# A change to a kernel

A Trainium2 kernel in raw Bass. Each change is traced through the code before it is run; then its result is given, and at the end why.

## The inputs

From the reference program:

~~~python
D_MODEL = 1024
BATCH = 1
SEQ = 1024
DEPTH = 1
DEC_BATCH = 1
DEC_SEQ = 64
PAST_LEN = 128
CHUNK = 64
SB_HEADS = 8
SB_HEAD_DIM = 128
SB_WIDTH = SB_HEADS * SB_HEAD_DIM
Q_BLOCK = 128
HG_HEADS = 8
HG_KEY_DIM = 128
HG_VAL_DIM = 128
HG_KEY_WIDTH = HG_HEADS * HG_KEY_DIM
HG_VAL_WIDTH = HG_HEADS * HG_VAL_DIM
HG_BLOCK = CHUNK // 4
LB_FLOOR = 1e-30
N_EXPERTS = 64
TOP_K = 8
N_GROUPS = 8
TOPK_GROUPS = 4
D_EXPERT = 256
D_SHARED = 256
ROUTE_SCALE = 2.5
EXPERT_BLOCK = 128
NEG_BIG = -1e9
ALPHA = (2 * DEPTH) ** 0.25
BETA = (8 * DEPTH) ** -0.25
LN_EPS = 1e-5
RMS_EPS = 1e-6
IN_SPLITS = (SB_WIDTH, SB_WIDTH, SB_WIDTH, HG_KEY_WIDTH, HG_KEY_WIDTH, HG_VAL_WIDTH, HG_VAL_WIDTH, D_MODEL, D_MODEL)
IN_WIDTH = sum(IN_SPLITS)
kernel_name = "stickbreak_hgrn2_moe_deepnorm_stream"
F32 = jnp.float32
_drawn_inputs = setup_inputs
def setup_inputs(seed: int = 0) -> dict:
    key = jax.random.key(seed)
    ks = jax.random.split(key, 24)
    def nrm(k, shape, scale):
        return jax.random.normal(k, shape, F32) * scale
    col_scale = jnp.asarray(np.concatenate(
        [np.full((s,), BETA if i in (2, 5) else 1.0, np.float32) for i, s in enumerate(IN_SPLITS)]))
    return {
        "x_prompt": nrm(ks[0], (BATCH, SEQ, D_MODEL), 1.0),
        "x_sample": nrm(ks[1], (DEC_BATCH, DEC_SEQ, D_MODEL), 1.0),
        "cache_sb_k": nrm(ks[2], (DEPTH, DEC_BATCH, PAST_LEN, SB_HEADS, SB_HEAD_DIM), 1.0),
        "cache_sb_v": nrm(ks[3], (DEPTH, DEC_BATCH, PAST_LEN, SB_HEADS, SB_HEAD_DIM), BETA),
        "state_hgrn": nrm(ks[4], (DEPTH, DEC_BATCH, HG_HEADS, HG_KEY_DIM, HG_VAL_DIM), 0.5),
        "ln_in_g": 1.0 + nrm(ks[5], (D_MODEL,), 0.02),
        "ln_in_b": nrm(ks[6], (D_MODEL,), 0.02),
        "w_in": nrm(ks[7], (DEPTH, D_MODEL, IN_WIDTH), D_MODEL ** -0.5) * col_scale,
        "w_out": nrm(ks[8], (DEPTH, SB_WIDTH, D_MODEL), SB_WIDTH ** -0.5 * BETA),
        "hg_norm": 1.0 + nrm(ks[9], (DEPTH, HG_VAL_DIM), 0.02),
        "hg_lb_logits": nrm(ks[10], (DEPTH, HG_KEY_WIDTH), 0.1),
        "ln1_g": 1.0 + nrm(ks[11], (DEPTH, D_MODEL), 0.02),
        "ln1_b": nrm(ks[12], (DEPTH, D_MODEL), 0.02),
        "w_router": nrm(ks[13], (DEPTH, D_MODEL, N_EXPERTS), D_MODEL ** -0.5),
        "router_bias": nrm(ks[14], (DEPTH, N_EXPERTS), 0.01),
        "w_exp_gate": nrm(ks[15], (DEPTH, N_EXPERTS, D_MODEL, D_EXPERT), D_MODEL ** -0.5),
        "w_exp_up": nrm(ks[16], (DEPTH, N_EXPERTS, D_MODEL, D_EXPERT), D_MODEL ** -0.5),
        "w_exp_down": nrm(ks[17], (DEPTH, N_EXPERTS, D_EXPERT, D_MODEL), D_EXPERT ** -0.5 * BETA),
        "w_sh_gate": nrm(ks[18], (DEPTH, D_MODEL, D_SHARED), D_MODEL ** -0.5),
        "w_sh_up": nrm(ks[19], (DEPTH, D_MODEL, D_SHARED), D_MODEL ** -0.5),
        "w_sh_down": nrm(ks[20], (DEPTH, D_SHARED, D_MODEL), D_SHARED ** -0.5 * BETA),
        "ln2_g": 1.0 + nrm(ks[21], (DEPTH, D_MODEL), 0.02),
        "ln2_b": nrm(ks[22], (DEPTH, D_MODEL), 0.02),
    }
def setup_inputs(seed=0):
    import zlib
    import numpy as np
    out = dict(_drawn_inputs(seed))
    spreads = {}
    factors = {'cache_sb_k': 3.578, 'state_hgrn': 8.0, 'hg_norm': 3.02, 'ln2_g': 2.749, 'ln2_b': 2.828}
    for name, (base, spread) in spreads.items():
        noise = np.random.default_rng([zlib.crc32(name.encode()), seed]).standard_normal(out[name].shape)
        drawn = base * np.exp(spread * noise) if base else spread * noise
        out[name] = __import__('jax').numpy.asarray(drawn.astype(out[name].dtype))
    for name, factor in factors.items():
        out[name] = (out[name] * factor).astype(out[name].dtype)
    return out
~~~

## The kernel

This version passes the check below. Parts that the changes do not touch are left out, as marked.

~~~python
from contextlib import ExitStack
import concourse.bass as bass
import numpy as np
from concourse import mybir
F32 = mybir.dt.float32
I32 = mybir.dt.int32
U32 = mybir.dt.uint32
F32R = mybir.dt.float32r
ACT = mybir.ActivationFunctionType
ALU = mybir.AluOpType
AX = mybir.AxisListType
P = 128
D = 1024
KT = D // P
SEQ, DEC, PAST = 1024, 64, 128
T = SEQ + DEC
NT = (T + P - 1) // P
HEADS = 8
NE, NGRP, TOPG, TOPK = 64, 8, 4, 8
EPG = NE // NGRP
FE = 256
ROUTE_SCALE = 2.5
NEG_BIG = -1e9
ALPHA = 2.0 ** 0.25
LN_EPS, RMS_EPS = 1e-5, 1e-6
LB_FLOOR = 1e-30
SCALE = P ** -0.5
LN_SHIFT = 50
LN2 = float(np.log(2.0))
# ... lines 30 to 35 stand in the diff
QUAD = 32
GROUPS = CAP // QUAD
DEEP = 3
PLACE_CAP = [next(cap for end, cap in RANK_CAPS if r < end) for r in range(NE)]
LEAST = min(PLACE_CAP)
OVB = max(min(n * -(-(T - LEAST) // P), (T * TOPK - n * (LEAST + 1)) // P + n) for n in range(1, NE + 1)
          if n * (LEAST + 1) <= T * TOPK)
SLOTS = NE * CAP + OVB * P
LEVELS = [1, 2, 4, 8, 16, 32, 64]
NL = len(LEVELS)
CHUNKS = [(0, 368), (368, 368), (736, 352)]
(C_SQ, C_SK, C_SV, C_HQ, C_HF, C_HI, C_HG, C_GS, C_GH) = range(0, 9 * D, D)
def rows(t):
    return P if t < NT - 1 else T - P * (NT - 1)
def absolute(dve, out, x):
    return dve.scalar_tensor_tensor(out=out, in0=x, scalar=-1.0, in1=x, op0=ALU.mult, op1=ALU.max)
class Chain:
    def __init__(self, eng, sem):
        self.eng, self.sem, self.n = eng, sem, 0
    def __call__(self, ins):
        self.n += 1
        ins.then_inc(self.sem, 1)
        self.eng.wait_ge(self.sem, self.n)
class Phase:
    def __init__(self, nc, names, software_dma=()):
# ... lines 61 to 95 left out
def build(nc, a, o):
    ctx = ExitStack()
    with ctx:
        def sb(name, shape, dt=F32):
            return ctx.enter_context(nc.sbuf_tensor(name, shape, dt))
# ... lines 101 to 109 left out
        before = sb("before", [P, P])
# ... lines 111 to 116 left out
        dest_d = dram("dest_d", [P, NT, TOPK], U32)
        picks_d = dram("picks_d", [P, NT, TOPK], U32)
        pairs_d = dram("pairs_d", [P, NT * TOPK * 2], U32)
        step_d, limit_d = dram("step_d", [P, NE]), dram("limit_d", [P, NE])
        def first_experts(stack, suffix):
            return [stack.enter_context(nc.sbuf_tensor(n + suffix, shape, dt)) for n, shape, dt in (
                ("wg", [P, 2, KT, FE], F32), ("wu", [P, 2, KT, FE], F32), ("wd", [P, 2, 2, D], F32), ("xg", [P, 2, GROUPS, D // 4], F32),
                ("tab", [P, NE, 2], U32), ("tabw", [P, NE, 2], F32), ("tb", [NE, CAP, 2], U32), ("tbf", [NE, CAP], F32),
# ... lines 125 to 140 left out
        with Phase(nc, " ".join((SHARED_SEMAPHORES, BRIDGE_SEMAPHORES, EXPERT_SEMAPHORES))) as (block, sems):
# ... lines 142 to 148 left out
            bufs = [wg, wu, wd, xg] + [c2.enter_context(nc.sbuf_tensor(n, shape, F32)) for n, shape in (
                ("sl", [P, 2 * CAP]), ("yo", [P, 2, 2, D]))]
# ... lines 151 to 154 left out
def constants(nc, ident, ones, before):
    with Phase(nc, "set_up") as (block, (set_up,)):
        @block.gpsimd
        def _(pool):
# ... lines 159 to 162 left out
            pool.affine_select(out=before[:, :], in_=before[:, :], compare_op=ALU.is_ge, fill=0.0, base=-1,
                               pattern=[[1, P]], channel_multiplier=-1).then_inc(set_up, 1)
            pool.affine_select(out=ident[:, :], in_=ident[:, :], compare_op=ALU.not_equal, fill=1.0, base=0,
                               pattern=[[-1, P]], channel_multiplier=1).then_inc(set_up, 1)
# ... lines 167 to 178 left out
COLUMNS = {"q": C_SQ, "k": C_SK, "v": C_SV, "hq": C_HQ, "hf": C_HF, "hi": C_HI, "hg": C_HG, "gs": C_GS, "gh": C_GH}
PARTS = [(0, 256), (256, 256), (512, 256), (768, 256), (SEQ, DEC)]
# ... lines 181 to 183 left out
def attention_units():
# ... lines 185 to 189 left out
    out.append((3, NT - 1, SEQ, DEC, 0, True, True, False))
    out.append((3, -1, SEQ, DEC, 0, False, False, True))
    return out
class MixerSteps:
    def __init__(self):
        self.list, self.groups, self.last, self.at = [], [], [], {}
# ... lines 196 to 198 left out
        for h in range(HEADS):
# ... lines 200 to 205 left out
            todo = self.three("hg", h) + self.three("gh", h) + self.three("gs", h)
# ... lines 207 to 225 left out
    def next_head(self, h):
        return sum((self.three(k, h) for k in ("hq", "v", "q", "k", "V", "K")), []) + [("X", h, 0)]
# ... lines 228 to 245 left out
def mixer(nc, a, o, xn_d, st, xT, woh, wol, ps, ident, ones, before, trir, cap, masks, lbc, small, mT_d):
    S = MixerSteps()
# ... lines 248 to 251 left out
    base = 4
# ... lines 253 to 256 left out
    with ExitStack() as c:
        def sb(name, shape, dt=F32):
            return c.enter_context(nc.sbuf_tensor(name, shape, dt))
        w = c.enter_context(Weights(nc, "w_mix"))
        qT, kT, rT, bT, kh, tmp, lsa, hg, gh, gs, oT, osbT = (
            sb(n + "_m", [P, T]) for n in "qT kT rT bT kh tmp lsa hg gh gs oT osbT".split())
# ... lines 263 to 279 left out
        with Phase(nc, "arrived0 arrived1 rounded split mm_done act_read dve_read hn_in ck_in cv_in s_in v_out k_out s_out m_out "
# ... lines 281 to 304 left out
            def destination(kind, h, i):
# ... lines 306 to 308 left out
                if kind == "X":
# ... lines 310 to 313 left out
                return {"q": qT, "k": kT, "v": rT, "hf": bT, "hi": rT, "hg": hg, "gh": gh, "gs": gs, "N": rs}[kind][:, c0:c0 + cw]
            def source(n):
# ... lines 316 to 319 left out
                if kind == "X":
                    return ps[:, bank, 0:P]
                return ps[:, bank, 0:CHUNKS[i][1]]
            def room_for(eng, kind, h, seen):
# ... lines 324 to 332 left out
                if kind == "gs":
                    eng.wait_ge(m_out, 16 * h)
            @block.sync
            def _(sp):
# ... lines 337 to 355 left out
                def cache_keys_in(h):
                    if h:
                        sp.wait_ge(mm_done, S.at["X", h - 1, 0] + 1)
# ... lines 359 to 363 left out
                def merged_out(h):
                    sp.wait_ge(merged, h + 1 if h < HEADS - 1 else HEADS - 1 + len(CHUNKS))
                    sp.dma_start(mT_d[:, h, :], gs[:, :]).then_inc(m_out, 16)
# ... lines 367 to 395 left out
                for g in range(2, NG):
                    load(g)
                    h, i = (g - base) // 9, (g - base) % 9
                    if g >= base and i == 3:
# ... lines 400 to 408 left out
                    if g >= base and i == (5 if h + 1 < HEADS else 4) and h:
                        merged_out(h - 1)
                    if g >= base and i == 6 and h + 1 < HEADS:
# ... lines 412 to 427 left out
            def _(pe):
                def fill(span):
                    for n in range(*span):
# ... lines 431 to 450 left out
                        elif kind == "X":
# ... lines 452 to 461 left out
                def attention(h):
                    u0 = NU * h
                    def scores(n):
# ... lines 465 to 474 left out
                        if j < 0:
                            S.wait_evacuated(pe, read, "X", h, 1)
# ... lines 477 to 523 left out
                    for n in range(NU + 1):
                        if n + LEAD < NU:
                            scores(n + LEAD)
                        fill(S.attn[h][n])
# ... lines 528 to 533 left out
                def hgrn(h):
                    def products(cn):
                        j, c0, m, slot, xo = NT * h + cn, cn * P, rows(cn), cn // 2 % 2, cn % 2 * P
# ... lines 537 to 545 left out
                        for i in SLOT_LEVELS[cn // 2]:
                            xs = x[:, slot, i, xo:xo + m]
# ... lines 548 to 553 left out
                        pe.transpose(ps[:m, KE, 0:P], x[:, slot, NL, xo:xo + m], ident[:, :]).then_inc(ke_done, 1)
# ... lines 555 to 577 left out
                    fill(S.hgrn[h][0])
                    products(0)
                    for cn in range(NT):
                        if cn + 1 < NT:
                            products(cn + 1)
                        fill(S.hgrn[h][cn + 1])
# ... lines 584 to 593 left out
                for t in range(NT):
                    turn(t)
                    if t in (3, 4, 6, 7):
                        n = (3, 4, 6, 7).index(t)
                        fill((n, n + 1))
                fill((4, S.pre[1]))
# ... lines 600 to 602 left out
                fill(S.tail)
            @block.scalar
            def _(act):
                seen = set()
                rounded_next = base
# ... lines 608 to 697 left out
                def hgrn(h):
# ... lines 699 to 717 left out
                    act.activation(eb[:, 0:NT - 1], bT[:, P - 1:SEQ:P], ACT.Exp).then_inc(eb_done, 1)
# ... lines 719 to 725 left out
                    for cn in range(NT):
# ... lines 727 to 731 left out
                        if cn == 5:
# ... lines 733 to 735 left out
                            for kind in ("hg", "gh", "gs"):
# ... lines 737 to 739 left out
                            sigmoid(gs[:, :], gs[:, :])
                            log_set()
                        if cn in (3, 7, 8):
                            b, width = cn // 4 * 512 if cn < 8 else SEQ, DEC if cn == 8 else 512
# ... lines 744 to 791 left out
            def _(dve):
# ... lines 793 to 810 left out
                def last_gates():
                    dve.wait_ge(silu_done, 2 * HEADS)
                    dve.wait_ge(sg_done, 4 * HEADS)
                    dve.tensor_tensor(gs[:, :], gs[:, :], osbT[:, :], ALU.mult).then_inc(g_done, 1)
                    dve.tensor_tensor(gh[:, :], gh[:, :], hg[:, :], ALU.mult).then_inc(g_done, 1)
                def last_merge():
# ... lines 817 to 823 left out
                    for i, (c0, cw) in enumerate(CHUNKS):
# ... lines 825 to 829 left out
                        dve.tensor_tensor(gs[:, part], gs[:, part], gh[:, part], ALU.add).then_inc(merged, 1)
# ... lines 831 to 911 left out
                def hgrn(h):
                    def seg(ap, w_, hw, side):
                        return ap[:, 0:w_].rearrange("p (g u) -> p g u", u=2 * hw)[:, :, side * hw:side * hw + hw]
                    def diffs(p):
# ... lines 916 to 924 left out
                        for i in SLOT_LEVELS[p]:
                            hw = LEVELS[i]
                            mid = b.rearrange("p (g u) -> p g u", u=2 * hw)[:, :, hw - 1:hw].to_broadcast([P, cw // (2 * hw), hw])
# ... lines 928 to 932 left out
                        dve.tensor_tensor(x[:, e0, NL, 0:cw].rearrange("p (g u) -> p g u", u=u),
                                          bs[:, :, u - 1:u].to_broadcast([P, cw // u, u]), bs, ALU.subtract).then_inc(diff_done, 1)
                    def scores(cn):
# ... lines 936 to 945 left out
                        dve.tensor_reduce(aT[:m, j % 2, 0:m], pm[:m, j % 2, 0:s, 0:m].rearrange("p l t -> p t l"), AX.X,
# ... lines 947 to 1054 left out
            def _(pool):
                g = 0
                def split_due(done):
                    nonlocal g
                    while g < NG and (g < 2 or S.last[g - 2] <= done):
# ... lines 1060 to 1062 left out
                        if g < base:
                            pool.tensor_copy(w.high[:, g % 2, :, :], w.raw[:, g % 2, :, :]).then_inc(rounded, 1)
                            pool.wait_ge(rounded, g + 1)
                        else:
                            pool.wait_ge(high_ready, g - base + 1)
                        split_low(pool, w.low[:, g % 2, :, :], w.raw[:, g % 2, :, :], w.high[:, g % 2, :, :]).then_inc(split, 1)
                        g += 1
                def merge(h, i):
# ... lines 1071 to 1082 left out
                    if i == 2:
                        pool.wait_ge(u_raw, 3 * h + 3)
                        pool.tensor_tensor(gs[:, :], gs[:, :], gh[:, :], ALU.add).then_inc(merged, 1)
# ... lines 1086 to 1102 left out
                def hgrn(h):
# ... lines 1104 to 1124 left out
                    for cn in range(NT):
# ... lines 1126 to 1135 left out
                        if cn == 7:
# ... lines 1137 to 1142 left out
                            pool.tensor_tensor(gs[:, :], gs[:, :], osbT[:, :], ALU.mult).then_inc(g_done, 1)
# ... lines 1144 to 1150 left out
                def keep(ap, at, pattern, cm):
                    nonlocal n
                    pool.affine_select(out=ap, in_=ap, compare_op=ALU.is_ge, fill=0.0, base=at, pattern=pattern,
                                       channel_multiplier=cm).then_inc(built, 1)
# ... lines 1155 to 1179 left out
                    attention(h)
                    hgrn(h)
SHARED_SEMAPHORES = "kept yo0 yo1 xi0 xi1 stored0 stored1 y_left y_right x_clear tab_s early_in"
BRIDGE_SEMAPHORES = ("r_in par_in m_in0 m_in1 x_in0 x_in1 m_high m_low mm_done sum_done dve_s var_ready root_ready scaled y_ready t_done h_copied "
                     "r_done s_done chosen_done routed pos_done slot_read dest_done sent filled w_in g_done u_done sl_done h_done d_done pooled "
                     "cnt_done ranked ordered planned tb_in tb_f tbT_done")
EXPERT_SEMAPHORES = ("x_g_in0 x_g_in1 x_g_in2 x_u_in0 x_u_in1 x_u_in2 x_d_in0 x_d_in1 x_dh x_dl x_xt_done x_g_done x_u_done x_s_done x_h_s "
                     "x_h_high x_h_done x_d_done x_y_ready x_w_ready x_st0 x_st1 x_h2_clear x_y_merged x_ahead_in")
def bridge(nc, block, both, sems, a, ps, ident, ones, before, st, woh, wol, mT_d, xn_d, h2_d, ys_d, tok_d, plan_d, gates_d, only_d, dest_d,
           picks_d, pairs_d, step_d, limit_d, place, order, early):
    ewg, ewu, ewd, exg, tab, tabw, tb, tbf, twice, tabq = early
    FILL = SLOTS // P
    with ExitStack() as c:
        def sb(name, shape, dt=F32):
            return c.enter_context(nc.sbuf_tensor(name, shape, dt))
        mT = sb("mTo", [P, 2, HEADS, P])
        mh, ml = (sb(n, [P, 2, HEADS, P], F32R) for n in ("mTh", "mTl"))
        gcol, bcol = sb("gcol1", [P, D]), sb("bcol1", [P, D])
        y = sb("y1", [P, 2, D])
        xT = sb("h2T", [P, KT, T])
        wr, rb = sb("wr", [P, KT, NE]), sb("rb", [P, NE])
        wg, wu, wd = sb("swg", [P, KT, FE]), sb("swu", [P, KT, FE]), sb("swd", [P, 2, D])
        hT, sl, ys = sb("shT", [P, 2, T]), sb("ssl", [P, 2, 368]), sb("ys", [P, 2, D])
        gates, chosen = sb("gates", [P, NT, NE]), sb("chosen", [P, NT, NE])
        picks = sb("picks", [P, NT, TOPK], U32)
# ... lines 1205 to 1213 stand in the diff
        pairs = sb("pairs", [P, NT, TOPK, 2], U32)
        dest = sb("dest", [P, NT, TOPK], U32)
        num = sb("num", [P, 4, NE])
        quad, quarter = xT[:NE, 0, 0:GROUPS * P].rearrange("e (g q s) -> e g q s", g=GROUPS, q=4), sb("quarter", [P, 1])
        numi, rowi, rowf = sb("numi", [P, NE], I32), sb("rowi", [P, 1], I32), sb("rowf", [P, 1])
# ... lines 1219 to 1225 stand in the diff
        tie, key, more, fewer, room, limit = (hot[:, k, :] for k in range(6))
        OB, TB, RB, POS, G, U = (0, 1), 2, 4, 5, 6, 7
        NUM, BASE, STEP, _ = (num[:, k, :] for k in range(4))
        gu = [(f, ci) for ci in range(3) for f in range(2)]
        down = [(t, b) for t in range(NT) for b in range(2)]
        kept, yo0, yo1, xi0, _, stored0, stored1, y_left, y_right, x_clear, tab_s, early_in = both
        (r_in, par_in, m_in0, m_in1, x_in0, x_in1, m_high, m_low, mm_done, sum_done, dve_s, var_ready, root_ready,
         scaled, y_ready, t_done, h_copied, r_done, s_done, chosen_done, routed, pos_done, slot_read, dest_done, sent,
         filled, w_in, g_done, u_done, sl_done, h_done, d_done, pooled, cnt_done, ranked, ordered, planned,
         tb_in, tb_f, tbT_done) = sems
        x_in, m_in, stored, y_out = (x_in0, x_in1), (m_in0, m_in1), (stored0, stored1), (yo0, yo1)
        def cols(b):
            return slice(b * 512, (b + 1) * 512)
        @block.sync
        def _(sp):
            def m_load(t):
                m = rows(t)
                if t >= 2:
                    sp.wait_ge(m_low, t - 1)
                sp.dma_start(mT[:, t % 2, :, 0:m], mT_d[:, :, t * P:t * P + m]).then_inc(m_in[t % 2], 16)
            def x_load(t):
                m = rows(t)
                if t >= 2:
                    sp.wait_ge(stored[t % 2], 16 * (t // 2))
                    sp.wait_ge(t_done, t - 1)
                sp.dma_start(y[:m, t % 2, :], xn_d[t * P:t * P + m, :]).then_inc(x_in[t % 2], 16)
            m_load(0)
            x_load(0)
            m_load(1)
            x_load(1)
            sp.dma_start(gcol[:, :], a["ln1_g"][0].partition_broadcast(P)).then_inc(par_in, 16)
            sp.dma_start(bcol[:, :], a["ln1_b"][0].partition_broadcast(P)).then_inc(par_in, 16)
            sp.dma_start(wr[:, :, :], a["w_router"][0].rearrange("(k p) n -> p k n", p=P)).then_inc(r_in, 16)
            sp.dma_start(rb[:, :], a["router_bias"][0].partition_broadcast(P)).then_inc(r_in, 16)
            sp.wait_ge(pooled, 4)
            sp.dma_start(tok_d.rearrange("(p n) o -> p (n o)", p=P), fill[:, :]).then_inc(filled, 16)
            for dst, n in ((wg, "w_sh_gate"), (wu, "w_sh_up"), (wd, "w_sh_down")):
                sp.dma_start(dst[:, :, :], a[n][0].rearrange("(k p) n -> p k n", p=P)).then_inc(w_in, 16)
            for t in range(NT):
                m = rows(t)
                if t + 2 < NT:
                    m_load(t + 2)
                sp.wait_ge(y_ready, t + 1)
                sp.dma_start(h2_d[t * P:t * P + m, :], y[:m, t % 2, :]).then_inc(stored[t % 2], 16)
                if t + 2 < NT:
                    x_load(t + 2)
            sp.wait_ge(mm_done, 2 * NT)
            for e in range(STATIC):
                for raw, n in ((ewg, "w_exp_gate"), (ewu, "w_exp_up")):
                    sp.dma_start(raw[:, e, :, :], a[n][0, e]).then_inc(early_in, 16)
                sp.dma_start(ewd[:, e, :, :], a["w_exp_down"][0, e].rearrange("(k p) n -> p k n", p=P)).then_inc(early_in, 16)
# ... lines 1277 to 1284 stand in the diff
            sp.dma_start(tb[:, :, :].rearrange("e s o -> e (s o)"), tok_d[0:NE * CAP, :].rearrange("(e s) o -> e (s o)", e=NE)) \
                .then_inc(tb_in, 16)
            sp.wait_ge(planned, 1)
            sp.dma_start(plan_d[0:OVB, :], plan[0:OVB, 0:1]).then_inc(kept, 16)
            sp.dma_start(plan_d[OVB:OVB + 1, :], plan[0:1, 1:2]).then_inc(kept, 16)
            sp.dma_start(only_d[:, :], only[0:OVB, :]).then_inc(kept, 16)
            sp.dma_start(step_d[:, :], STEP).then_inc(kept, 16)
            sp.dma_start(limit_d[:, :], limit[:, :]).then_inc(kept, 16)
            sp.wait_ge(early_in, 16 * 3 * STATIC)
            sp.wait_ge(stored[0], 16 * 5)
            sp.wait_ge(stored[1], 16 * 4)
        @block.tensor
        def _(pe):
            def project(t, b):
                m = rows(t)
                if b == 0:
                    pe.wait_ge(m_low, t + 1)
                if t:
                    pe.wait_ge(sum_done, 2 * (t - 1) + b + 1)
                for k in range(HEADS):
                    mm = split_product(pe, ps[:m, OB[b], :], mh[:, t % 2, k, 0:m], ml[:, t % 2, k, 0:m], woh[:, k, cols(b)],
                                       wol[:, k, cols(b)], k == 0, k == HEADS - 1)
                mm.then_inc(mm_done, 1)
            def turn(t):
                m = rows(t)
                pe.wait_ge(y_ready, t + 1)
# ... lines 1311 to 1325 left out
            def positions(t):
# ... lines 1327 to 1330 left out
                mm = pe.matmul(ps[:m, POS, 0:NE], before[:m, :m], chosen[:m, t, :], start=True, stop=t == 0)
# ... lines 1332 to 1334 left out
            def counts():
# ... lines 1336 to 1338 left out
                pe.matmul(ps[:, RB, 0:NE], ones[:DEC, :], chosen[:DEC, t, :], start=False, stop=True)
                pe.matmul(ps[:NE, RB, NE:NE + 1], acc[:, t % 2, :], ones[:, 0:1], start=True, stop=False)
                pe.matmul(ps[:NE, RB, NE:NE + 1], chosen[:DEC, t, :], ones[:DEC, 0:1], start=False, stop=True).then_inc(cnt_done, 1)
# ... lines 1342 to 1420 left out
        @block.vector
        def _(dve):
            ch = Chain(dve, dve_s)
            def sums(t):
                m = rows(t)
                stt = st[:m, t % 2, :]
                dve.wait_ge(x_in[t % 2], 16 * (t // 2 + 1))
                for b in range(2):
                    half = y[:m, t % 2, cols(b)]
                    dve.wait_ge(mm_done, 2 * t + b + 1)
                    dve.scalar_tensor_tensor(out=half, in0=half, scalar=ALPHA, in1=ps[:m, OB[b], :], op0=ALU.mult,
                                             op1=ALU.add).then_inc(sum_done, 1)
                    dve.wait_ge(sum_done, 2 * t + b + 1)
                    ch(dve.bn_stats(stt[:, 6 * b:6 * b + 6], half))
                ch(dve.bn_aggr(stt[:, 12:14], stt[:, 0:12]))
                dve.tensor_scalar(stt[:, 14:15], stt[:, 13:14], LN_EPS, None, ALU.add).then_inc(var_ready, 1)
            def scale(t):
                m = rows(t)
                yt, stt = y[:m, t % 2, :], st[:m, t % 2, :]
                dve.wait_ge(root_ready, t + 1)
                ch(dve.reciprocal(stt[:, 16:17], stt[:, 15:16]))
                ch(dve.tensor_scalar(yt, yt, stt[:, 12:13], stt[:, 16:17], ALU.subtract, ALU.mult))
                if t == 0:
                    dve.wait_ge(par_in, 32)
                dve.tensor_tensor(yt, yt, gcol[:m, :], ALU.mult).then_inc(scaled, 1)
# ... lines 1446 to 1473 stand in the diff
                    dve.wait_ge(pos_done, t)
                if t == 0:
                    dve.tensor_copy(acc[:, 1, :], chosen[:, 0, :]).then_inc(chosen_done, 1)
                elif t < NT - 1:
                    dve.wait_ge(chosen_done, t)
                    dve.tensor_tensor(acc[:, (t + 1) % 2, :], acc[:, t % 2, :], chosen[:, t, :], ALU.add).then_inc(chosen_done, 1)
                ch(dve.tensor_tensor(gates[:m, t, :], chosen[:m, t, :], sc, ALU.mult))
                ch(dve.tensor_reduce(tot[:m, 0:1], gates[:m, t, :], AX.X, ALU.add))
                ch(dve.reciprocal(tot[:m, 1:2], tot[:m, 0:1]))
                mm = dve.tensor_scalar(gates[:m, t, :], gates[:m, t, :], tot[:m, 1:2], ROUTE_SCALE, ALU.mult, ALU.mult)
                mm.then_inc(routed, 1)
                dve.wait_ge(routed, t + 1)
            def slots(t):
                m = rows(t)
                dve.wait_ge(pos_done, t + 1)
                pos = ps[:m, POS, 0:NE]
                B = [m, TOPK, NE]
# ... lines 1491 to 1503 stand in the diff
                dve.wait_ge(dest_done, t + 1)
            def hidden(n):
                f, ci = gu[n]
                c0, cw = CHUNKS[ci]
                dve.wait_ge(sl_done, n + 1)
                dve.wait_ge(u_done, n + 1)
                dve.tensor_tensor(hT[:, f, c0:c0 + cw], sl[:, n % 2, 0:cw], ps[:, U, 0:cw], ALU.mult).then_inc(h_done, 1)
            def ranks():
                for out, number in ((tie, NUM), (tie_col, rowf[:, 0:1])):
                    ch(dve.tensor_scalar(out[:, :], number, -1.0, float(STATIC), ALU.mult, ALU.add))
                    ch(dve.tensor_scalar(out[:, :], out[:, :], 0.0, float(NE * 2 * SEQ), ALU.max, ALU.mult))
                    ch(dve.tensor_tensor(out[:, :], out[:, :], number, ALU.subtract))
                dve.wait_ge(cnt_done, 1)
                ch(dve.scalar_tensor_tensor(out=key[:, :], in0=ps[:, RB, 0:NE], scalar=float(NE), in1=tie[:, :], op0=ALU.mult,
                                            op1=ALU.add))
                ch(dve.scalar_tensor_tensor(out=key_col[:NE, :], in0=ps[:NE, RB, NE:NE + 1], scalar=float(NE), in1=tie_col[:NE, :],
                                            op0=ALU.mult, op1=ALU.add))
                ch(dve.tensor_scalar(more[:NE, :], key[:NE, :], key_col[:NE, 0:1], None, ALU.is_gt))
                ch(dve.tensor_reduce(place_col[:NE, :], more[:NE, :], AX.X, ALU.add))
                ch(dve.tensor_scalar(fewer[:NE, :], key[:NE, :], key_col[:NE, 0:1], None, ALU.is_lt))
                dve.tensor_scalar(place[:NE, :], NUM[:NE, :], place_col[:NE, 0:1], None, ALU.is_equal).then_inc(ranked, 1)
            def blocks():
                dve.wait_ge(ordered, 1)
                ch(dve.tensor_copy(order[0:1, :], ps[0:1, RB, 2 * NE:3 * NE]))
                ends = [end for end, _ in RANK_CAPS]
                sizes = [cap for _, cap in RANK_CAPS]
                for n in range(len(sizes) - 1):
                    ch(dve.tensor_scalar(cnt[:, 0, :], ps[:, RB, 3 * NE:4 * NE], float(ends[n]), float(sizes[n + 1] - sizes[n]), ALU.is_ge,
                                         ALU.mult))
                    if n == 0:
                        ch(dve.tensor_scalar(room[:, :], cnt[:, 0, :], float(sizes[0]), None, ALU.add))
                    else:
                        ch(dve.tensor_tensor(room[:, :], room[:, :], cnt[:, 0, :], ALU.add))
                ch(dve.tensor_tensor(cnt[:, 0, :], ps[:, RB, 0:NE], room[:, :], ALU.subtract))
                for k in range(-(-(T - LEAST) // P)):
                    ch(dve.tensor_scalar(cnt[:, 1, :], cnt[:, 0, :], float(P * k), None, ALU.is_gt))
                    if k == 0:
                        ch(dve.tensor_copy(cnt[:, 2, :], cnt[:, 1, :]))
                    else:
                        ch(dve.tensor_tensor(cnt[:, 2, :], cnt[:, 2, :], cnt[:, 1, :], ALU.add))
                ch(dve.tensor_tensor_scan(cnt[:, 3, :], one64[:, :], cnt[:, 2, :], 0.0, ALU.mult, ALU.add))
                ch(dve.tensor_tensor(cnt[:, 1, :], cnt[:, 3, :], cnt[:, 2, :], ALU.subtract))
                ch(dve.tensor_tensor(limit[:, :], BASE, room[:, :], ALU.add))
                ch(dve.tensor_scalar(STEP, cnt[:, 1, :], float(P), float(NE * CAP), ALU.mult, ALU.add))
                ch(dve.tensor_tensor(STEP, STEP, limit[:, :], ALU.subtract))
                ch(dve.tensor_scalar(cnt[:, 0, :], cnt[:, 3, :], rowf[:, 0:1], None, ALU.is_le))
                ch(dve.tensor_reduce(planf[:, 0:1], cnt[:, 0, :], AX.X, ALU.add))
                ch(dve.tensor_scalar(planf[:, 0:1], planf[:, 0:1], float(NE - 1), None, ALU.min))
                ch(dve.tensor_copy(planf[:, 1:2], cnt[:, 3, NE - 1:NE]))
                ch(dve.tensor_copy(plan[:, :], planf[:, :]))
                dve.tensor_scalar(only[:, :], NUM, planf[:, 0:1], None, ALU.is_equal).then_inc(planned, 1)
            def tables():
                dve.wait_ge(tb_in, 16)
                dve.tensor_copy(quad[:, :, :, :], tb[:, :, 0].rearrange("e (g s) -> e g s", g=GROUPS).unsqueeze(2)
# ... lines 1558 to 1564 stand in the diff
                dve.wait_ge(tbT_done, 2)
                for j, m in ((0, P), (1, CAP - P)):
                    dve.tensor_copy(tab[:m, :, j], ps[:m, RB, 2 * j * NE:(2 * j + 1) * NE]).then_inc(tab_s, 1)
                    dve.tensor_copy(tabw[:, :, j], ps[:, RB, (2 * j + 1) * NE:(2 * j + 2) * NE]).then_inc(tab_s, 1)
            dve.wait_ge(m_high, 1)
            split_low(dve, ml[:, 0, :, :], mT[:, 0, :, :], mh[:, 0, :, :]).then_inc(m_low, 1)
            dve.wait_ge(pooled, 4)
# ... lines 1572 to 1577 stand in the diff
                scale(t)
                if t == 5:
                    hidden(0)
                if t == 8:
                    hidden(2)
                if t >= 2:
                    route(t - 2)
                if t == 6:
                    hidden(1)
                if t == 8:
                    hidden(3)
                if t >= 3:
                    slots(t - 3)
            route(NT - 2)
            slots(NT - 3)
            route(NT - 1)
            slots(NT - 2)
            hidden(4)
            slots(NT - 1)
            ranks()
            hidden(5)
            blocks()
            tables()
        @block.scalar
        def _(act):
# ... lines 1603 to 1677 left out
        def _(pool):
            def low(t):
                m = rows(t)
                tile = [x[:, t % 2, :, 0:m] for x in (mT, mh, ml)]
                pool.wait_ge(m_high, t + 1)
                split_low(pool, tile[2], tile[0], tile[1]).then_inc(m_low, 1)
            def shift(t):
                m = rows(t)
                pool.wait_ge(scaled, t + 1)
                pool.tensor_tensor(y[:m, t % 2, :], y[:m, t % 2, :], bcol[:m, :], ALU.add).then_inc(y_ready, 1)
            def send(t):
                m = rows(t)
                pool.wait_ge(dest_done, t + 1)
                if t == 0:
                    pool.wait_ge(filled, 16)
                for k in range(TOPK):
                    pool.indirect_dma_start(out=tok_d[:, :], out_offset=bass.IndirectOffsetOnAxis(ap=dest[:m, t, k:k + 1], axis=0),
                                            in_=pairs[:m, t, k, :], in_offset=None, bounds_check=last_slot,
                                            oob_is_err=False).then_inc(sent, 16)
            last_slot = pool.to_reg(SLOTS - 1)
            pool.memset(fill[:, :], NOBODY).then_inc(pooled, 1)
            pool.iota(tokens[:, :], pattern=[[P, NT]], base=0, channel_multiplier=1).then_inc(pooled, 1)
            pool.iota(numi[:, :], pattern=[[1, NE]], base=0, channel_multiplier=0).then_inc(pooled, 1)
            pool.iota(rowi[:, :], pattern=[[0, 1]], base=0, channel_multiplier=1).then_inc(pooled, 1)
            pool.wait_ge(m_low, 1)
# ... lines 1703 to 1716 stand in the diff
                    low(t + 1)
                shift(t)
                if t >= 4:
                    send(t - 4)
            for t in range(NT - 4, NT):
                send(t)
            pool.wait_ge(stored[0], 16 * 5)
            pool.wait_ge(stored[1], 16 * 4)
            last_quarter = pool.to_reg(4 * T - 1)
            pool.wait_ge(mm_done, 2 * NT)
            pool.memset(exg[:, :, :, :], 0.0).then_inc(x_clear, 1)
            pool.wait_ge(x_clear, 1)
            pool.wait_ge(tab_s, 1)
            for g in range(-(-PLACE_CAP[0] // QUAD)):
                pool.indirect_dma_start(out=exg[:, 0, g, :], out_offset=None, in_=h2_d[:, :].rearrange("t (q n) -> (t q) n", q=4),
                                        in_offset=bass.IndirectOffsetOnAxis(ap=tabq[:, g, 0:1], axis=0),
                                        bounds_check=last_quarter, oob_is_err=False).then_inc(xi0, 16)
def experts(nc, block, both, sems, a, ps, ident, h2_d, ys_d, order, tab, tabw, tabq, bufs):
    wg, wu, wd, xg, sl, yo = bufs
    second = [cap - P for cap in PLACE_CAP]
    tiles = [1 + (n > 0) for n in second]
    groups = [-(-cap // QUAD) for cap in PLACE_CAP]
    upto = [sum(tiles[:e]) for e in range(NE + 1)]
    of_buffer = [[sum(tiles[r] for r in range(b, e, 2)) for e in range(NE + 1)] for b in range(2)]
    gathered = [[sum(groups[r] for r in range(b, e, 2)) for e in range(NE + 1)] for b in range(2)]
    doubles = [upto[e] - e for e in range(NE + 1)]
    GB, UB, DB = (0, 1), (2, 3), (4, 5, 6, 7)
    with ExitStack() as c:
        def sb(name, shape, dt=F32):
            return c.enter_context(nc.sbuf_tensor(name, shape, dt))
# ... lines 1747 to 1749 left out
        xT = sb("xgT", [P, 2, KT, CAP])
        hT = sb("hT", [P, 2 * CAP])
# ... lines 1752 to 1985 left out
def late_slots(nc, tok_d, dest_d, picks_d, pairs_d, step_d, limit_d):
    with ExitStack() as c:
        def sb(name, shape, dt=F32):
            return c.enter_context(nc.sbuf_tensor(name, shape, dt))
        dest, picks = sb("ldest", [P, NT, TOPK], U32), sb("lpicks", [P, NT, TOPK], U32)
        pairs, step = sb("lpairs", [P, NT, TOPK, 2], U32), sb("lstep", [P, NE])
        numi, num, limit = sb("lnumi", [P, NE], I32), sb("lnum", [P, NE]), sb("llimit", [P, NE])
        lim = sb("llim", [P, NT * TOPK])
        pf, df, before = (sb(n, [P, NT * TOPK]) for n in ("lpf", "ldf", "lbefore"))
        hot, prod = sb("lhot", [P, TOPK, NE]), sb("lprod", [P, TOPK, NE])
        with Phase(nc, "lin numbered ldve placed lout", ("lout",)) as (block, (lin, numbered, ldve, placed, lout)):
            @block.sync
            def _(sp):
                for dst, src in ((dest[:, :, :], dest_d[:, :, :]), (picks[:, :, :], picks_d[:, :, :]), (step[:, :], step_d[:, :]),
# ... lines 2000 to 2003 left out
            def _(dve):
# ... lines 2005 to 2008 left out
                ch(dve.tensor_copy(pf[:, :], picks[:, :, :].rearrange("p t k -> p (t k)")))
                for t in range(NT):
                    mine = slice(t * TOPK, (t + 1) * TOPK)
                    B = [P, TOPK, NE]
                    ch(dve.tensor_tensor(hot[:, :, :], num[:, :].unsqueeze(1).to_broadcast(B),
                                         pf[:, mine].unsqueeze(2).to_broadcast(B), ALU.is_equal))
                    ch(dve.tensor_tensor(prod[:, :, :], hot[:, :, :], step[:, :].unsqueeze(1).to_broadcast(B), ALU.mult))
                    ch(dve.tensor_reduce(df[:, mine], prod[:, :, :], AX.X, ALU.add))
                    ch(dve.tensor_tensor(prod[:, :, :], hot[:, :, :], limit[:, :].unsqueeze(1).to_broadcast(B), ALU.mult))
                    ch(dve.tensor_reduce(lim[:, mine], prod[:, :, :], AX.X, ALU.add))
                ch(dve.tensor_copy(before[:, :], dest[:, :, :].rearrange("p t k -> p (t k)")))
                ch(dve.tensor_scalar(pf[:, :], before[:, :], float(LATE), -float(LATE), ALU.is_ge, ALU.mult))
                ch(dve.tensor_tensor(before[:, :], before[:, :], pf[:, :], ALU.add))
                ch(dve.tensor_tensor(pf[:, :], before[:, :], lim[:, :], ALU.is_lt))
                ch(dve.tensor_scalar(pf[:, :], pf[:, :], 16.0 * LATE, None, ALU.mult))
                ch(dve.tensor_tensor(df[:, :], df[:, :], before[:, :], ALU.add))
                ch(dve.tensor_tensor(df[:, :], df[:, :], pf[:, :], ALU.add))
                dve.tensor_copy(dest[:, :, :].rearrange("p t k -> p (t k)"), df[:, :]).then_inc(placed, 1)
# ... lines 2027 to 2033 left out
            def _(pool):
                last_slot = pool.to_reg(SLOTS - 1)
                pool.iota(numi[:, :], pattern=[[1, NE]], base=0, channel_multiplier=0).then_inc(numbered, 1)
                pool.wait_ge(placed, 1)
                for t in range(NT):
                    m = rows(t)
                    for k in range(TOPK):
                        pool.indirect_dma_start(out=tok_d[:, :], out_offset=bass.IndirectOffsetOnAxis(ap=dest[:m, t, k:k + 1], axis=0),
                                                in_=pairs[:m, t, k, :], in_offset=None, bounds_check=last_slot,
                                                oob_is_err=False).then_inc(lout, 16)
                pool.wait_ge(lout, 16 * NT * TOPK)
def overflow(nc, a, ps, ident, h2_d, ys_d, tok_d, plan_d, gates_d, only_d, dest_d, picks_d, pairs_d, step_d, limit_d, bufs):
    wg, wu, wd, xg, sl, yo = bufs
    with ExitStack() as c:
        idx = c.enter_context(nc.sbuf_tensor("oidx", [P, 2], U32))
        gr, on, pr = (c.enter_context(nc.sbuf_tensor(n, [P, NE], F32)) for n in ("ogr", "oon", "opr"))
# ... lines 2050 to 2055 left out
        with nc.Fori(0, OVB) as i:
            with nc.If(i < total):
                with Phase(nc, "oin ocl ox ot ocp ogu os oh od osc oy oout oblocks", ("ox", "oout")) as (block, (
                        oin, cleared, ox, ot, ocp, ogu, os_, oh, od, osc, oy, oout, oblocks)):
                    first = NE * CAP + i * P
# ... lines 2061 to 2112 left out
                    def _(dve):
# ... lines 2114 to 2123 left out
                        dve.tensor_reduce(wt_[:, :], pr[:, :], AX.X, ALU.add).then_inc(osc, 1)
# ... lines 2125 to 2193 left out
_OUTS = [(1, SEQ, D), (1, DEC, D), (1, 1, SEQ, HEADS, P), (1, 1, SEQ, HEADS, P), (1, 1, HEADS, P, P),
# ... lines 2195 to 2211 left out
~~~

## The check

Each version is built for the chip and then run in the instruction-level simulator with its race detector on. The run must end, and the outputs must be finite and agree with the reference within bounds. A version can fail by a data race, a semaphore race, a deadlock, NaN or inf, wrong values, a read of memory that it has not written, or a refusal by the build. The simulator fills memory that was never written with NaN and refuses most reads of bytes that still belong to an earlier tile.

## Change 1, to the kernel above

~~~diff
--- before.py
+++ after.py
@@ -30,6 +30,7 @@
 CAP = 192
 LOW = 64
 LATE = 1 << 16
+KEYS = 2 * SEQ
 NOBODY = 4 * T
 STATIC = 2
 RANK_CAPS = [(4, 192), (10, 176), (28, 160), (40, 152), (50, 144), (NE, 128)]
@@ -1205,9 +1206,9 @@
         s = sb("rs_", [P, 2, NE])
         sbm, rep = sb("sbm", [P, NE]), sb("rep", [P, NE])
         g8, gs = sb("g8", [P, NGRP, 8]), sb("gs", [P, NGRP])
-        cmp_ = sb("cmp_", [P, 2, NGRP, NGRP])
-        earlier = sb("earlier", [P, NGRP, NGRP])
-        rank, top, tot = sb("rank", [P, 3, NGRP]), sb("top", [P, 8]), sb("tot", [P, 2])
+        best, left, barred = sb("best", [P, 8]), sb("left", [P, NGRP]), sb("barred", [P, NGRP])
+        top, last_key, tot = sb("top", [P, 8]), sb("last_key", [P, 8]), sb("tot", [P, 2])
+        code, key_base = sb("code", [P, NE]), sb("key_base", [P, NE])
         only = sb("only", [P, NE])
         fill = sb("fill", [P, 2 * FILL], U32)
         tokens = sb("tokens", [P, NT], U32)
@@ -1219,7 +1220,7 @@
         cnt, slot = sb("cnt", [P, 4, NE]), sb("slot", [P, NE])
         acc = sb("acc", [P, 2, NE])
         hot, prod = sb("hot", [P, TOPK, NE]), sb("prod_", [P, TOPK, NE])
-        pf, df = sb("pf", [P, TOPK]), sb("df", [P, TOPK])
+        pf = sb("pf", [P, TOPK])
         one64 = sb("one64", [P, NE])
         plan, planf = sb("plan", [P, 2], I32), sb("planf", [P, 2])
         tie_col, key_col, place_col = (sb(n, [P, 1]) for n in ("tie_col", "key_col", "place_col"))
@@ -1277,8 +1278,8 @@
             sp.wait_ge(routed, NT)
             sp.dma_start(gates_d[0:SEQ, :].rearrange("(t p) e -> p t e", p=P), gates[:, 0:NT - 1, :]).then_inc(kept, 16)
             sp.dma_start(gates_d[SEQ:T, :], gates[:DEC, NT - 1, :]).then_inc(kept, 16)
+            sp.wait_ge(dest_done, NT)
             sp.dma_start(picks_d[:, :, :], picks[:, :, :]).then_inc(kept, 16)
-            sp.wait_ge(dest_done, NT)
             sp.dma_start(dest_d[:, :, :], dest[:, :, :]).then_inc(kept, 16)
             sp.dma_start(pairs_d[:, :], pairs[:, :, :, :].rearrange("p t k o -> p (t k o)")).then_inc(kept, 16)
             sp.wait_ge(sent, 16 * NT * TOPK)
@@ -1446,28 +1447,22 @@
             def route(t):
                 m = rows(t)
                 sc = s[:m, t % 2, :]
-                B = [m, NGRP, NGRP]
                 if t == 0:
-                    dve.wait_ge(pooled, 9)
+                    dve.wait_ge(pooled, 7)
                     dve.wait_ge(r_in, 32)
                 dve.wait_ge(s_done, t + 1)
                 ch(dve.tensor_tensor(sbm[:m, :], sc, rb[:m, :], ALU.add))
                 for g in range(NGRP):
                     ch(dve.max(g8[:m, g, :], sbm[:m, g * EPG:(g + 1) * EPG]))
                 ch(dve.tensor_tensor(gs[:m, :], g8[:m, :, 0], g8[:m, :, 1], ALU.add))
-                own, other = gs[:m, :].unsqueeze(2).to_broadcast(B), gs[:m, :].unsqueeze(1).to_broadcast(B)
-                ch(dve.tensor_tensor(cmp_[:m, 0, :, :], other, own, ALU.is_gt))
-                ch(dve.tensor_tensor(cmp_[:m, 1, :, :], other, own, ALU.is_equal))
-                ch(dve.tensor_tensor(cmp_[:m, 1, :, :], cmp_[:m, 1, :, :], earlier[:m, :, :], ALU.mult))
-                ch(dve.tensor_tensor(cmp_[:m, 0, :, :], cmp_[:m, 0, :, :], cmp_[:m, 1, :, :], ALU.add))
-                ch(dve.tensor_reduce(rank[:m, 0, :], cmp_[:m, 0, :, :], AX.X, ALU.add))
-                ch(dve.tensor_scalar(rank[:m, 1, :], rank[:m, 0, :], float(TOPG), None, ALU.is_lt))
-                ch(dve.tensor_scalar(rank[:m, 2, :], rank[:m, 1, :], -1.0, -NEG_BIG, ALU.add, ALU.mult))
+                ch(dve.max(last_key[:m, :], gs[:m, :]))
+                ch(dve.tensor_copy(best[:m, 0:TOPG], last_key[:m, 0:TOPG]))
+                ch(dve.match_replace(left[:m, :], best[:m, :], gs[:m, :], 4 * NEG_BIG))
+                ch(dve.tensor_scalar(barred[:m, :], left[:m, :], 2 * NEG_BIG, -2 * NEG_BIG, ALU.is_lt, ALU.mult))
                 v3 = sbm[:m, :].rearrange("p (g e) -> p g e", g=NGRP)
-                ch(dve.tensor_tensor(v3, v3, rank[:m, 1, :].unsqueeze(2).to_broadcast([m, NGRP, EPG]), ALU.mult))
-                ch(dve.tensor_tensor(v3, v3, rank[:m, 2, :].unsqueeze(2).to_broadcast([m, NGRP, EPG]), ALU.add))
+                ch(dve.scalar_tensor_tensor(out=v3, in0=barred[:m, :].unsqueeze(2).to_broadcast([m, NGRP, EPG]), scalar=NEG_BIG, in1=v3,
+                                            op0=ALU.add, op1=ALU.min))
                 ch(dve.max(top[:m, :], sbm[:m, :]))
-                ch(dve.max_index(picks[:m, t, :], top[:m, :], sbm[:m, :]))
                 ch(dve.match_replace(rep[:m, :], top[:m, :], sbm[:m, :], 4 * NEG_BIG))
                 ch(dve.tensor_scalar(chosen[:m, t, :], rep[:m, :], 2 * NEG_BIG, None, ALU.is_lt))
                 if t >= 1:
@@ -1491,13 +1486,14 @@
                 ch(dve.tensor_scalar(slot[:m, :], pos, float(CAP), float(LATE), ALU.is_ge, ALU.mult))
                 dve.tensor_tensor(slot[:m, :], slot[:m, :], pos, ALU.add).then_inc(slot_read, 1)
                 dve.wait_ge(slot_read, t + 1)
-                ch(dve.tensor_tensor(slot[:m, :], slot[:m, :], BASE[:m, :], ALU.add))
-                ch(dve.tensor_copy(pf[:m, :], picks[:m, t, :]))
-                ch(dve.tensor_tensor(hot[:m, :, :], NUM[:m, :].unsqueeze(1).to_broadcast(B),
+                ch(dve.tensor_tensor(slot[:m, :], slot[:m, :], key_base[:m, :], ALU.add))
+                ch(dve.tensor_tensor(slot[:m, :], slot[:m, :], chosen[:m, t, :], ALU.mult))
+                ch(dve.max(last_key[:m, :], slot[:m, :]))
+                ch(dve.max_index(picks[:m, t, :], last_key[:m, :], slot[:m, :]))
+                ch(dve.tensor_scalar(pf[:m, :], picks[:m, t, :], float(CAP - KEYS), -1.0, ALU.mult, ALU.add))
+                ch(dve.tensor_tensor(dest[:m, t, :], pf[:m, :], last_key[:m, :], ALU.add))
+                ch(dve.tensor_tensor(hot[:m, :, :], code[:m, :].unsqueeze(1).to_broadcast(B),
                                      pf[:m, :].unsqueeze(2).to_broadcast(B), ALU.is_equal))
-                ch(dve.tensor_tensor(prod[:m, :, :], hot[:m, :, :], slot[:m, :].unsqueeze(1).to_broadcast(B), ALU.mult))
-                ch(dve.tensor_reduce(df[:m, :], prod[:m, :, :], AX.X, ALU.add))
-                ch(dve.tensor_copy(dest[:m, t, :], df[:m, :]))
                 ch(dve.tensor_copy(pairs[:m, t, :, 0], tokens[:m, t:t + 1].to_broadcast([m, TOPK])))
                 ch(dve.tensor_tensor(prod[:m, :, :], hot[:m, :, :], gates[:m, t, :].unsqueeze(1).to_broadcast(B), ALU.mult))
                 dve.tensor_reduce(pairs[:m, t, :, 1].bitcast(F32), prod[:m, :, :], AX.X, ALU.add).then_inc(dest_done, 1)
@@ -1558,7 +1554,7 @@
                                 .to_broadcast([NE, GROUPS, 4, QUAD])).then_inc(tb_f, 1)
                 dve.tensor_copy(tbf[:, :], tb[:, :, 0]).then_inc(tb_f, 1)
                 dve.tensor_copy(twice[:, :, :], tb[:, P:P + LOW, 1].bitcast(F32).unsqueeze(1).to_broadcast([NE, 2, LOW])).then_inc(tb_f, 1)
-                dve.wait_ge(pooled, 13)
+                dve.wait_ge(pooled, 11)
                 dve.wait_ge(tbT_done, 1)
                 dve.tensor_scalar(tabq[:, :, :].rearrange("p g e -> p (g e)"), ps[:, POS, 0:GROUPS * NE], 4.0, quarter[:, 0:1], ALU.mult,
                                   ALU.add).then_inc(tab_s, 1)
@@ -1572,6 +1568,9 @@
             ch(dve.tensor_copy(NUM, numi[:, :]))
             ch(dve.tensor_copy(rowf[:, 0:1], rowi[:, :]))
             ch(dve.tensor_scalar(BASE, NUM, float(CAP), None, ALU.mult))
+            ch(dve.tensor_scalar(key_base[:, :], NUM, float(KEYS), 1.0, ALU.mult, ALU.add))
+            ch(dve.tensor_scalar(code[:, :], NUM, float(CAP - KEYS), -1.0, ALU.mult, ALU.add))
+            ch(dve.memset(best[:, :], -4 * NEG_BIG))
             ch(dve.memset(one64[:, :], 1.0))
             for t in range(NT):
                 sums(t)
@@ -1703,14 +1702,10 @@
             low(1)
             for x in (picks[:, NT - 1, :], dest[:, NT - 1, :], pairs[:, NT - 1, :, :]):
                 pool.memset(x, 0).then_inc(pooled, 1)
-            pool.memset(earlier[:, :, :], 1.0).then_inc(pooled, 1)
-            pool.wait_ge(pooled, 8)
-            pool.affine_select(out=earlier[:, :, :], in_=earlier[:, :, :], compare_op=ALU.is_ge, fill=0.0, base=-1,
-                               pattern=[[1, NGRP], [-1, NGRP]], channel_multiplier=0).then_inc(pooled, 1)
-            pool.wait_ge(pooled, 9)
+            pool.wait_ge(pooled, 7)
             for q in range(4):
                 pool.memset(quarter[QUAD * q:QUAD * (q + 1), :], float(q)).then_inc(pooled, 1)
-            pool.wait_ge(pooled, 13)
+            pool.wait_ge(pooled, 11)
             pool.wait_ge(par_in, 32)
             for t in range(NT):
                 if t >= 1 and t + 1 < NT:
~~~

### Trace

1. The hunks in order.
 - `KEYS = 2 * SEQ` adds the constant 2048.
 - Buffers: `cmp_`, `earlier`, `rank` and `df` go. `best`, `left`, `barred`, `last_key` ([P,8] each) and `code`, `key_base` ([P,NE] each) come.
 - Sync queue: the store of `picks` moves behind `sp.wait_ge(dest_done, NT)`.
 - `route`: the `pooled` wait drops from 9 to 7. Group ranking becomes max, copy, match_replace, compare and a fused add/min. `max_index` leaves.
 - `slots`: keys from `key_base`, `max`, `max_index`, then `pf`, `dest`, `hot`.
 - `tables`: the `pooled` wait drops from 13 to 11.
 - Vector prologue: `key_base`, `code` and `best` are filled.
 - GpSimd: the memset and select of `earlier` leave, and its waits become 7 and 11.

2. Count of `pooled`. The memset of `fill` and three iotas give 4. The three memsets over `picks`, `dest` and `pairs` give 7. The four `quarter` memsets give 11. `pool.wait_ge(pooled, 7)` stands before the quarter memsets, so the 8th increment cannot issue until the 7th has landed. The Vector wait for 7 in `route(0)` is therefore met by one fixed set of increments, and `tables` waits for the total, 11. The sync wait for 4 keeps its meaning. Scalar and tensor lines partly left out may use `pooled`; nothing printed shows a stale 13.

3. Does removing the select take a needed ordering with it? The old wait for 8 guarded only `earlier`, whose readers in `route` are gone. The memset of `picks[:, NT - 1, :]` is in the first 7, and the Vector engine's write of that slice now comes in `slots(8)`, long after the `route(0)` wait. Ordered.

4. Group choice by hand. `gs[:m, :]` has 8 values, so `dve.max(last_key, gs)` returns all eight, sorted. `best[:, 0:4]` takes the top four. `best[:, 4:8]` holds -4 * NEG_BIG = 4e9 from the prologue memset, which no group score equals. `match_replace` then puts -4e9 at four places of `left`. On a tie each of the equal entries replaces one occurrence in turn, taking the earlier first, as `earlier` did. Every one of these calls goes through `ch`, so each result is complete before it is read.

5. The mask. `barred = (left < -2e9) * 2e9` is 2e9 for the four chosen groups and 0 otherwise. The fused instruction computes min(barred - 1e9, v3): for a chosen group min(1e9, v3) = v3, otherwise -1e9. The old code gave v*0 - 1e9 = -1e9. `out` and `in1` are the identical access pattern, so elementwise aliasing is exact, with no shifted overlap. `in0` is a step-0 broadcast over two free dimensions, the shape the removed tensor_tensor calls took. All operands start at partition 0 in SBUF, so the Trainium skill's hazard of two SBUF inputs in different quadrants does not arise.

6. The top eight of `sbm` lie among 32 open experts, so `rep` and `chosen` still mark exactly eight per row. `top` and `rep` keep their roles in marking `chosen`, and `picks` is not written in `route` any more.

7. Keys. Do two experts ever share a key? `slot` is pos, plus 65536 where pos >= 192, plus 2048*e + 1. pos is below 1088. 65536 is 32*2048, so a late expert e meets the band of e+32. In that band an on-time entry has offset below 192 and a late one at least 192. An on-time entry of e+32 thus differs from a late entry of e. Two late entries differ by their bands. Keys are distinct, and the possible collision closes on the 192 threshold.

8. Unchosen experts. Multiplying by `chosen` makes them 0, while a chosen key is at least 1 (e = 0, pos = 0). The eight maxima are therefore exactly the eight chosen, and `max_index` never meets the tied zeros. The `+ 1.0` in `key_base` is what secures expert 0.

9. Decoding. `pf` = e*(192-2048) - 1 = -1856e - 1. `dest` = pf + key = 192e + pos, plus 65536 if late. For e = 0, pos = 0: key 1, pf -1, dest 0. For e = 31, pos = 100: key 63589, pf -57537, dest 6052 = 31*192+100. For e = 63, pos = 200 (late): key 65536+200+129024+1 = 194761, pf -116929, dest 77832 = 12096+200+65536. Old code gave BASE + slot, the same. All magnitudes stay under 2^24, where the Trainium skill's Vector page says converted integers are exact in fp32.

10. Operand types. `picks` is U32 into an arithmetic tensor_scalar with an F32 output; that page says integer operands are converted. `dest` is a U32 output from F32 inputs, a nonnegative whole number, as the removed copy from `df` also produced. No PSUM write or GpSimd access to PSUM is added.

11. `hot` compares `code`, computed from NUM by the same two operations on the same integers, with `pf`. Equality is exact, so each row of `hot` is one-hot, and the gate reduction into `pairs` picks expert e's gate. `dest` and `pairs` agree per k. `last_key` is shared by `route` and `slots`, all on the Vector queue with a `ch` wait between uses.

12. Does a reader need picks in score order? `late_slots` finds step and limit per k from picks, adds them to the matching dest, and sends the matching pair. It is indifferent to permutation. `limit` and `hot` alias only in `ranks`, after `slots(8)`.

13. The moved store. `max_index` for t precedes the `dest_done` increment of t through the chain, so after `dest_done` = NT all of `picks` is complete. Under its old place after `routed` it would race; the move closes that. `kept` counts are unchanged. The padding rows 64 to 127 of the last tile keep their zero memset.

14. First reads. `key_base`, `code` and the upper half of `best` are filled over 128 partitions before the t loop and after `pooled` 4 and NUM; the last tile uses `[:m]`, m = 64. Space shrinks: 512+256+96+32 = 896 bytes leave and 640 come. `BASE` is still read by `blocks`. No printed line still names `df`, `rank`, `cmp_` or `earlier`.

15. Weighing. No fault has been found. The riskiest new access is the sync store of `picks`, now written late in `slots`; `sp.wait_ge(dest_done, NT)` ahead of it closes it. The remaining doubt is builder treatment of the fused broadcast operand and the U32 tensor_scalar input. The forecast is a pass.

Verdict before the run: it passes the check (chance of passing: 88 in 100).

### Result

The version passed the check. It also gave the right result on a Trainium2 chip.

## Why change 1 passed

A near version failed with a data race:

~~~text
RaceCondition: Serialization hazard (Pool instruction with Q7 core 2 writing SBUF partitions 32-47 then Pool instruction with Q7 core 0 writing SBUF partitions 32-47): the earlier instruction is Pool instruction #996 and engine Pool is only synchronized with Pool instructions through #988 when the current instruction issues; two Q7 cores both reading, or both writing, the same 16 SBUF partitions at the same time can corrupt data and hang the Pool engine (seen on trn2 hardware). Make the Pool engine wait for the earlier instruction's completion before it issues the current one.
Earlier instruction:
[cut]
~~~

From that version to this one:

~~~diff
--- before.py
+++ after.py
@@ -1279,6 +1279,6 @@
             sp.dma_start(gates_d[0:SEQ, :].rearrange("(t p) e -> p t e", p=P), gates[:, 0:NT - 1, :]).then_inc(kept, 16)
             sp.dma_start(gates_d[SEQ:T, :], gates[:DEC, NT - 1, :]).then_inc(kept, 16)
+            sp.wait_ge(dest_done, NT)
             sp.dma_start(picks_d[:, :, :], picks[:, :, :]).then_inc(kept, 16)
-            sp.wait_ge(dest_done, NT)
             sp.dma_start(dest_d[:, :, :], dest[:, :, :]).then_inc(kept, 16)
             sp.dma_start(pairs_d[:, :], pairs[:, :, :, :].rearrange("p t k o -> p (t k o)")).then_inc(kept, 16)
@@ -1703,4 +1703,5 @@
             for x in (picks[:, NT - 1, :], dest[:, NT - 1, :], pairs[:, NT - 1, :, :]):
                 pool.memset(x, 0).then_inc(pooled, 1)
+            pool.wait_ge(pooled, 7)
             for q in range(4):
                 pool.memset(quarter[QUAD * q:QUAD * (q + 1), :], float(q)).then_inc(pooled, 1)
~~~

The tightest spot is the GpSimd sequence around `quarter`. The memsets of `picks[:, NT - 1, :]`, `dest` and `pairs` start at partition 0, so core 2 writes partitions 32-47. The loop `quarter[QUAD * q:QUAD * (q + 1), :]` with q = 1 starts at 32, and cores count from the operand's start, so core 0 writes 32-47. That is the pair of cores in the near version's message. Its earlier instruction is likely one of the three memsets, since the details are cut.

The rule comes from the message: two Q7 cores must not write the same 16 partitions at once, so Pool must wait for the earlier instruction. The GPSIMD page agrees that consecutive Pool instructions are no barrier.

In the passing version `pool.wait_ge(pooled, 7)` makes the loop wait for 4 + 3 increments; the near version lacks that line. Before the change, the waits for 8 and 9 around `earlier` gave the order by the way. The wait for 11 then covers what follows the loop.

The near version also stored `picks` before `sp.wait_ge(dest_done, NT)`. By the code that store would race with `max_index` in `slots`; it was not the reported failure and was not run alone. The chip run gave the right result.

The trace in hindsight. Step 2 decided it, showing that the 8th increment "cannot issue until the 7th has landed", but it argued only from counts and never mapped Q7 cores to partitions.
Step 3 is false: "The old wait for 8 guarded only `earlier`". The waits for 8 and 9 also kept the 128-partition memsets ahead of the `quarter` loop.
Step 12 is false: "alias only in `ranks`"; `limit` is written in `blocks`. Its "adds them to the matching dest" is also false for the limit: `late_slots` adds the step and only compares with the limit (`ALU.is_lt`); the indifference to permutation still holds.
Step 14 is false: "No printed line still names `df`"; `late_slots` has its own.
Step 15 named the `picks` store as riskiest; it was a real risk, closed here, but not the reported one.
Step 2 also left open unseen `pooled` waits. The result settles these and the builder doubts over the broadcast operand and the U32 input.

To carry over. When a removed GpSimd block takes its waits along, map the Q7 cores of the instructions now adjacent, counting from each operand's start partition, and check that a wait separates two that write the same 16 partitions through different cores.
